# A change to a kernel

A Trainium2 kernel in Tile. Each change is traced through the code before it is run; then its result is given, and at the end why.

## The inputs

From the reference program:

~~~python
D_MODEL = 1024
BATCH = 1
SEQ = 256
DEPTH = 2
HEAD_DIM = 64
DIL_GROUPS = ((128, 1), (512, 4), (2048, 16))
HEADS_PER_DIL_GROUP = 4
N_HEADS_A = HEADS_PER_DIL_GROUP * len(DIL_GROUPS)
N_HEADS_B = 6
N_HEADS_C = 6
N_HEADS = N_HEADS_A + N_HEADS_B + N_HEADS_C
MIX_WIDTH = N_HEADS * HEAD_DIM
WIDTH_A = HEADS_PER_DIL_GROUP * HEAD_DIM
WIDTH_B = N_HEADS_B * HEAD_DIM
WIDTH_C = N_HEADS_C * HEAD_DIM
ROPE_DIM = HEAD_DIM // 4
ROPE_THETA = 500000.0
MOBA_BLOCK = 256
MOBA_TOPK = 3
MOBA_QCHUNK = 32
SB_QBLOCK = 128
D_FF = 4 * D_MODEL
N_BRANCHES = 3
NORM_EPS = 1e-6
IN_COLS = 3 * MIX_WIDTH + N_BRANCHES * D_MODEL
GRID_W = 64
CTX_LEN = 256
MIX_WIDTH_2 = D_MODEL
GROUP_WIDTH = MIX_WIDTH_2 // 2
N_Q_HEADS = GROUP_WIDTH // HEAD_DIM
N_KV_HEADS = N_Q_HEADS // 4
KV_WIDTH = N_KV_HEADS * HEAD_DIM
HYENA_WIDTH = GROUP_WIDTH
HYENA_ORDER = 2
HYENA_SHORT_CONV = 3
HYENA_EMB = 33
HYENA_HIDDEN = 64
HYENA_DECAY_TARGET = 1e-2
HYENA_SHORT_DECAY_PCT = 0.3
Q_BLOCK = 128
def setup_inputs(seed=0):
    out = dict(first_inputs(seed))
    for name, value in second_inputs(seed + 1).items():
        if name != "x":
            out[name + "_2"] = value
    return out
def setup_inputs(seed=0):
    import zlib
    import numpy as np
    out = dict(_drawn_inputs(seed))
    spreads = {}
    factors = {'glob_q_norm_2': 8.0,
     'glob_k_norm_2': 8.0,
     'hy_conv_b_2': 2.932,
     'win_q_norm_2': 8.0,
     'win_k_norm_2': 8.0,
     'win_sink_2': 8.0,
     'nat_q_norm_2': 8.0,
     'nat_k_norm_2': 8.0,
     'nat_rpb_2': 36.111}
    for name, (base, spread) in spreads.items():
        noise = np.random.default_rng([zlib.crc32(name.encode()), seed]).standard_normal(out[name].shape)
        drawn = base * np.exp(spread * noise) if base else spread * noise
        out[name] = jnp.asarray(drawn.astype(out[name].dtype))
    for name, factor in factors.items():
        out[name] = (out[name] * factor).astype(out[name].dtype)
    return out
~~~

## The kernel

This version passes the check below. Parts that the changes do not touch are left out, as marked.

~~~python
import math
from contextlib import ExitStack
import numpy as np
import concourse.bass as bass
import concourse.tile as tile
from concourse import mybir
F32 = mybir.dt.float32
F32R = mybir.dt.float32r
AF = mybir.ActivationFunctionType
ALU = mybir.AluOpType
PSUM = bass.MemoryType.PSUM
P = 128
T = 256
D = 1024
NCH = D // P
EPS = 1e-6
NEG = -1e30
def _rope1():
    inv = np.exp(np.float32(-math.log(500000.0)) * np.arange(0, 16, 2, dtype=np.float32) / np.float32(16)).astype(np.float32)
    ang = np.arange(T, dtype=np.float32)[:, None] * inv[None, :]
    cos, sin = np.cos(ang).T.astype(np.float32), np.sin(ang).T.astype(np.float32)
    c, s = np.ones((P, T), np.float32), np.zeros((P, T), np.float32)
    for h in (0, 64):
        c[h:h + 8], c[h + 8:h + 16] = cos, cos
        s[h:h + 8], s[h + 8:h + 16] = -sin, sin
    return c, s
# ... lines 27 to 31 left out
    add = lambda m: np.where(m, 0.0, NEG).astype(np.float32)
# ... lines 33 to 39 left out
    tri = -(kk[:, None] >= kk[None, :]).astype(np.float32)
# ... lines 41 to 51 left out
MAGIC = 12582912.0
SIN = [(-1.0) ** i / math.factorial(2 * i + 1) for i in range(10)]
TWO_PI = (6.28125, 0.0019353071795864769)
HYPOS = 33
SHUF8 = [i ^ 8 if i < 16 else i for i in range(32)]
QK_A = [("q", 0), ("q", 1), ("q", 2), ("q", 3), ("q", 4), ("q", 5), ("k", 0), ("k", 1), ("k", 2), ("k", 3), ("k", 4), ("k", 5)]
QK_B = [("q", 6), ("q", 7), ("k", 6), ("k", 7), ("q", 8), ("k", 8)]
QK_C = [("q", 9), ("q", 10), ("k", 9), ("k", 10), ("q", 11), ("k", 11)]
QK_ORDER = QK_A + QK_B + QK_C
GATE_ORDER = [b * 8 + 2 * i + j for i in range(4) for b in range(3) for j in range(2)]
HYPOS = 33
PERM = np.concatenate([np.arange(64) + 64 * h for p in range(4) for h in (p, p + 4)])
# ... lines 64 to 92 left out
    ft = np.concatenate([np.cos(th * t * 2 * j), np.cos(th * t * (2 * j + 1)), np.sin(th * t * 2 * j), np.sin(th * t * (2 * j + 1))], 1)
    ft[:, 256] = 0.0
    nyq = np.stack([np.cos(math.pi * t[:, 0]), 0 * t[:, 0]], 1)
    sh = t + 0.5
# ... lines 97 to 110 left out
def _fm_tiles(w):
    k, f = w.shape
    return w.reshape(k // P, P, f // P, P).transpose(2, 1, 0, 3).reshape(f // P, P, k)
def _tm_tiles(w, n):
    f = w.shape[1]
    return w.reshape(4, 2, P, f // n, n).transpose(3, 0, 2, 1, 4).reshape(4 * (f // n), P, 2 * n)
def _layout(inputs):
# ... lines 118 to 124 left out
        cols = np.concatenate([np.arange(P) + (0 if t == "q" else 1536) + P * i for t, i in QK_ORDER])
        qk.append(_fm_tiles(w[:, cols]))
        vv.append(_tm_tiles(w[:, 3072:4608], 384))
        cols = np.concatenate([np.arange(P) + 4608 + P * i for i in GATE_ORDER])
# ... lines 129 to 139 left out
    at = lambda names, sizes: dict(zip(names, np.cumsum((0,) + sizes)))
    off = at(("aq", "ak", "av", "hu", "ag", "hg"), (512, 128, 128, 1536, 512, 512))
    r = lambda t, n, p=False: off[t] + (PERM if p else np.arange(n))
    cols = np.concatenate([r("hu", 1536), r("ak", 256), r("aq", 512, True), r("ag", 512, True), r("hg", 512)])
    out["w2e"] = _fm_tiles(w[0][:, cols])
    off = at(("wq", "wk", "wv", "nq", "nk", "nv", "wg", "ng"), (512, 128, 128, 512, 512, 512, 512, 512))
    cols = np.concatenate([r("wk", 256), r("nk", 512), r("wq", 512, True), r("nq", 512), r("wg", 512, True), r("ng", 512)])
# ... lines 147 to 150 left out
    ada = a["w_ada_2"].reshape(2, NCH, P, 3072)
# ... lines 152 to 154 left out
    pair = lambda v: np.concatenate([v, v])[:, None]
# ... lines 156 to 172 left out
    ci = np.clip(cl[None, :] - cl[:, None] + 15, 0, 30)
    bias = np.where(ok[None], a["nat_rpb_2"][0][:, ri, ci], np.float32(NEG))
    out["rpb"] = bias.reshape(8, 2, P, T).transpose(0, 2, 1, 3).reshape(8, P, 2 * T)
    out.update(_C2)
    return {k: np.ascontiguousarray(v, dtype=np.float32) for k, v in out.items()}
class _K:
    NU = 52
    def __init__(self, tc, ctx, ins):
        self.tc, self.nc, self.ins = tc, tc.nc, ins
        pool = lambda n, **kw: ctx.enter_context(tc.tile_pool(name=n, bufs=1, **kw))
        self.res, self.wp, self.up, self.tp = pool("res"), pool("w"), pool("u"), pool("t")
        self.ps = pool("ps", space=PSUM)
    def psum(self, tag="mm"):
        return self.ps.tile([P, 512], F32, name="ps_" + tag, tag=tag, bufs={"mm": 3, "s": 3, "t": 1, "o": 1}[tag])
    def u(self, name, dtype=F32, shape=(P, 512)):
        return self.up.tile(list(shape), dtype, name=name, tag="u", bufs=self.NU)
    def pair(self, name):
        t = self.u(name, F32R)
        return t[:, :T], t[:, T:]
    def t2(self, name, dtype=F32, tag="q"):
        return self.tp.tile([P, 512], dtype, name=name, tag="t2" + tag, bufs={"a": 6, "q": 5, "h": 5}[tag])
    def t1(self, name, cols=T, tag="q"):
        if cols != T:
            return self.tp.tile([P, cols], F32, name=name, tag=f"t{cols}", bufs=24)
        return self.tp.tile([P, T], F32, name=name, tag="t1" + tag, bufs={"a": 2, "q": 6}[tag])
    def tmp(self, name, cols):
        return self.t1(name) if cols == T else self.t2(name)
    def load(self, src, name="c"):
        t = self.u(name)
        t = t[:src.shape[0], :src.shape[1]]
        self.nc.sync.dma_start(t, src)
        return t
    def table(self, after=()):
        ins = self.nc.scalar.preload_act_table_set("natural_log_exp_and_others")
        for i in after:
            self.tc.add_manual_dep(ins.ins, i.ins.name, mybir.DependencyInfo(mybir.DependencyClass.NoSync, mybir.DependencyReason.DATA),
                                   reason="behind the sigmoids")
    def split(self, hi, lo, v):
        self.nc.scalar.copy(hi, v)
        self.nc.vector.tensor_sub(lo, v, hi)
    def raw(self, src, n=1024):
        t = self.wp.tile([P, 1024], F32, name="raw", tag="raw", bufs=5)
        self.nc.sync.dma_start(t[:, :n], src)
        return t[:, :n]
    def weights(self, src, n=1024):
        raw = self.raw(src, n)
        hi = self.wp.tile([P, 1024], F32R, name="hi", tag="hi", bufs=3)
        lo = self.wp.tile([P, 1024], F32R, name="lo", tag="lo", bufs=3)
        self.split(hi[:, :n], lo[:, :n], raw)
        return hi, lo
    def mm3(self, out, w, x, start, stop):
        mm = self.nc.tensor.matmul
        (wh, wl), (xh, xl) = w, x
        mm(out, wh, xh, start=start, stop=False)
        mm(out, wh, xl, start=False, stop=False)
        mm(out, wl, xh, start=False, stop=stop)
    def fm(self, out, w, at, acts, start=True, stop=True):
        hi, lo = w
        n = len(acts)
        for c in range(n):
            s = slice((at + c) * P, (at + c + 1) * P)
            self.mm3(out, (hi[:, s], lo[:, s]), acts[c], start and c == 0, stop and c == n - 1)
    def tm(self, srcs, n, hs, emit):
        acc = {(i, t): self.psum("s" if i else "mm") for i in range(len(hs)) for t in range(2)}
        for c2, src in enumerate(srcs):
            hi, lo = self.weights(src, 2 * n)
            for (i, t), p in acc.items():
                s = slice(t * P, (t + 1) * P)
                for c in (2 * c2, 2 * c2 + 1):
                    cs = slice((c % 2) * n, (c % 2 + 1) * n)
                    xh, xl = hs[i][c]
                    self.mm3(p[:, :n], (xh[:, s], xl[:, s]), (hi[:, cs], lo[:, cs]), c == 0, c == NCH - 1)
        for (i, t), p in acc.items():
            emit(i, t, p[:, :n])
    def rsqrt(self, r, v, t):
        nc = self.nc
        nc.vector.tensor_scalar(t, v, EPS, None, op0=ALU.add)
        nc.scalar.activation(r, t, AF.Ln)
        nc.scalar.activation(r, r, AF.Exp, scale=-0.5)
        nc.vector.tensor_mul(t, t, r)
        nc.vector.scalar_tensor_tensor(t, t, -0.5, r, op0=ALU.mult, op1=ALU.mult)
        nc.vector.scalar_tensor_tensor(r, t, 1.5, r, op0=ALU.add, op1=ALU.mult)
    def square(self, acc, x, first):
        nc = self.nc
        if first:
            nc.scalar.activation(acc, x, AF.Square)
        else:
            sq = self.t1("sq")
            nc.scalar.activation(sq, x, AF.Square)
            nc.gpsimd.tensor_add(acc, acc, sq)
    def acc(self):
        return self.tp.tile([P, T], F32, name="acc", tag="acc", bufs=2)
    def rstd(self, acc):
        p = self.psum()
        self.nc.tensor.matmul(p[:, :T], self.mean, acc, start=True, stop=True)
        r = self.tp.tile([P, T], F32, name="rstd", tag="rstd", bufs=3)
        self.rsqrt(r, p[:, :T], self.t1("nt"))
        return r
    def sigmoids(self, pairs):
        nc = self.nc
        with self.tc.issue_after(self.last_exp.ins):
            done = [nc.scalar.activation(out, x, AF.Sigmoid) for out, x in pairs]
        self.table(done)
    def exp(self, *args, **kw):
        self.last_exp = self.nc.scalar.activation(*args, **kw)
    def exp_rows(self, sb, mn, scale, src=None):
        ls = self.t1("ls", 1)
        self.exp(sb, sb if src is None else src, AF.Exp, scale=scale, bias=mn, accum_out=ls)
        return ls
def _bc(ap, n):
    return ap[:, None, :].to_broadcast([P, n, ap.shape[-1]])
def _v3(t):
    return t.rearrange("p (a b) -> p a b", b=T)
def _half(half):
    return slice(half * 64, half * 64 + 64)
def block1(k, x, layers=(0, 1), fill=None):
    nc, ins = k.nc, k.ins
    g1 = k.res.tile([P, 40], F32, name="g1")
    nc.scalar.dma_start(g1, ins["g1"])
    acc = k.acc()
    for c in range(NCH):
        k.square(acc, x[c], c == 0)
    def gx(c, gi):
        g = g1[:, gi * 8 + c:gi * 8 + c + 1]
        hi, lo = k.pair("h")
        nc.scalar.activation(hi, x[c], AF.Copy, scale=g)
        nc.vector.scalar_tensor_tensor(lo, x[c], g, hi, op0=ALU.mult, op1=ALU.subtract)
        return hi, lo
    h = [gx(c, 2 * layers[0]) for c in range(NCH)]
    ct = [k.load(ins["c1"][:, 256 + 512 * i:768 + 512 * i], "c1") for i in range(5)]
    ropec, ropes = ct[0][:, :T], ct[0][:, T:]
    maska = (ct[1][:, :384], (ct[2], ct[3][:, :T]))
    maskb = (ct[1][:, 384:], (ct[3][:, T:],))
    maskc, tri = ct[4][:, :384], ct[4][:, 384:]
    for l in layers:
        rstd = rtok = None
        qkt, vt, oT = {}, {}, []
        def rstd_tok():
            p = k.psum()
            for t in range(2):
                nc.tensor.matmul(p[:, 2 * t:2 * t + 2], acc[:, t * P:(t + 1) * P], k.mean[:, :2], start=True, stop=True)
            r = k.t1("rtok", 4)
            k.rsqrt(r, p[:, :4], k.t1("ntok", 4))
            return r
        def qk_block(b, rope):
            nonlocal rstd, rtok
            p = k.psum()
            for f in range(2):
# ... lines 321 to 335 left out
        def v_group(n):
            def emit(i, t, p):
                v = k.u("v")[:, :384]
                nc.scalar.activation(v, p, AF.Copy, scale=rtok[:, 2 * t:2 * t + 1])
                vt[n, t] = v
            k.tm([ins["wv"][l, 4 * n + i] for i in range(4)], 384, [h], emit)
        def pv(o, head, half, pT, start, stop):
            n, off = divmod(head, 6)
            w = lambda t: vt[n, t][:, off * 64:off * 64 + 64]
            nc.tensor.matmul(o[_half(half), :T], w(0), pT[:, :T], start=start, stop=False)
            nc.tensor.matmul(o[_half(half), P:T], w(1), pT[:, T:T + P], start=False, stop=stop)
        def softmax_head(o, half, hs, masks):
            ps, ng = _half(half), len(hs)
            prob = []
# ... lines 350 to 382 left out
        def stick_head(o, half, hd):
# ... lines 384 to 395 left out
            nc.tensor.matmul(lp[:, :T], tri, e[:, :T], start=True, stop=False)
            nc.tensor.matmul(lp[:, P:T], k.neg1, e[:, T:T + P], start=False, stop=True)
            nc.tensor.matmul(lp[:, T:T + P], tri, e[:, T:T + P], start=True, stop=True)
            nc.vector.tensor_add(a, lp[:, :384], z)
            k.exp(a, a, AF.Exp)
            pv(o, hd, half, a, True, True)
        def head_pair(fn):
            o = k.psum("o")
            for half in range(2):
                fn(o, half)
            hi, lo = k.pair("oT")
            k.split(hi, lo, o[:, :T])
            oT.append((hi, lo))
        for b in range(6):
            qk_block(b, True)
        v_group(0)
        v_group(1)
        for p in range(2):
            head_pair(lambda o, half: softmax_head(o, half, [g * 4 + 2 * p + half for g in range(3)], maska))
        for b in range(6, 9):
            qk_block(b, True)
# ... lines 417 to 450 left out
        acc = k.acc()
# ... lines 452 to 458 left out
        for hf in range(2):
            u = []
            for b in range(8 * hf, 8 * hf + 8):
# ... lines 462 to 464 left out
                if rs2 is None:
                    rs2 = k.rstd(acc)
                    nc.vector.tensor_mul(rs2, rs2, rs2)
                    acc = k.acc()
                if fill:
                    fill(l, 1)
                r, uh, ul = k.t2("r"), k.u("uh", F32R), k.u("ul", F32R)
                nc.scalar.activation(r, p, AF.Relu)
                nc.vector.tensor_mul(r, r, r)
                k.split(uh, ul, r)
                for f in range(2):
                    s = slice(f * T, (f + 1) * T)
                    u.append((uh[:, s], ul[:, s]))
            if hf:
                h = []
                if fill:
                    fill(l, 2)
            for c in range(NCH):
                p = k.psum()
                for q in range(2):
                    k.fm(p[:, :T], k.weights(ins["wd"][l, 2 * hf + q, c]), 0, u[8 * q:8 * q + 8], q == 0, q == 1)
                t = k.t1("dn")
                nc.vector.tensor_mul(t, p[:, :T], rs2)
                nc.vector.tensor_add(x[c], x[c], t)
                if fill:
                    fill(l, 1)
                if hf:
                    if l != layers[-1]:
                        h.append(gx(c, 2 * l + 2))
                    k.square(acc, x[c], c == 0)
    rf = k.rstd(acc)
    for c in range(NCH):
        nc.vector.scalar_tensor_tensor(x[c], x[c], g1[:, 32 + c:33 + c], rf, op0=ALU.mult, op1=ALU.mult)
def ada(k):
    nc, ins, g2 = k.nc, k.ins, k.g2
    sc = k.res.tile([P, NCH, 2], F32, name="sc")
    e = k.res.tile([P, NCH, 2], F32, name="sce")
    b = k.res.tile([P, 2, 24], F32, name="bada")
    out = k.res.tile([P, 2, 24, 2], F32, name="adaT")
    nc.sync.dma_start(sc, ins["cond"])
    nc.sync.dma_start(b, ins["bada"])
    yield [(e, sc)]
    nc.vector.tensor_mul(sc, sc, e)
    groups = [[(l, s) for s in range(4)] for l in range(2)] + [[(l, s) for l in range(2) for s in (4, 5)]]
    for i, group in enumerate(groups):
        ps = k.psum("o")
        for c in range(NCH):
            raws = [k.raw(ins["wada"][i, c, :, 1024 * n:1024 * n + 1024]) for n in range(2)]
            for g in range(4):
                nc.tensor.matmul(ps[32 * g:32 * g + 2, :], sc[:, c, :], raws[g // 2][:, 512 * (g % 2):512 * (g % 2) + 512],
                                 start=c == 0, stop=c == NCH - 1)
            yield
        rows = k.t2("rows")
        nc.gpsimd.memset(rows, 0.0)
        tp = k.psum("o")
        for g in range(4):
            r = slice(32 * g, 32 * g + 2)
            nc.scalar.copy(rows[r, :], ps[r, :])
        for j in range(4):
            nc.tensor.transpose(tp[:, j * P:(j + 1) * P], rows[:, j * P:(j + 1) * P], k.ident)
        tv = tp.rearrange("p (a b) -> p a b", b=P)
        for g, (l, s) in enumerate(group):
            nc.vector.tensor_tensor(out[:, l, 4 * s:4 * s + 4, :], tv[:, :, 32 * g:32 * g + 2],
                                    b[:, l, 4 * s:4 * s + 4, None].to_broadcast([P, 4, 2]), op=ALU.add)
    for l in range(2):
        v = out[:, l, 8:16, :]
        nc.vector.tensor_scalar(v, v, 1.0, None, op0=ALU.add)
        nc.vector.tensor_tensor(v, v, g2[:, 8 * l:8 * l + 8, None].to_broadcast([P, 8, 2]), op=ALU.mult)
    k.ada = out
def hyena_spectra(k):
    nc, ins = k.nc, k.ins
    hz = k.load(ins["hz"], "hz")
    hm = k.load(ins["hm"], "hm")
    h = hz
    for i in range(2):
        ps = k.psum("s")
        nc.tensor.matmul(ps[:64, :T], hm[:HYPOS, :64] if i == 0 else hm[:, 64:128], h, start=True, stop=True)
        a = k.u("ha")[:64, :T]
        n = k.t1("hn")[:64]
# ... lines 544 to 546 left out
        for part in TWO_PI:
            nc.vector.scalar_tensor_tensor(a, n, -part, a, op0=ALU.mult, op1=ALU.add)
        t, p = k.t1("ht")[:64], k.u("hp")[:64, :T]
        nc.vector.tensor_mul(t, a, a)
        nc.vector.tensor_scalar(p, t, SIN[-1], SIN[-2], op0=ALU.mult, op1=ALU.add)
        for cf in SIN[-3::-1]:
            nc.vector.tensor_mul(p, p, t)
            nc.vector.tensor_scalar(p, p, cf, None, op0=ALU.add)
        nc.vector.tensor_mul(p, p, a)
        h = p
    ft = []
    for t in range(2):
        raw = k.raw(ins["hft"][:, 512 * t:512 * t + 512], 512)
        hi, lo = k.u("fth", F32R), k.u("ftl", F32R)
        k.split(hi, lo, raw)
        ft.append((hi, lo))
    ny = k.res.tile([P, 4], F32, name="ny")
    nyr = k.res.tile([P, 4], F32R, name="nyr")
    nc.sync.dma_start(ny, ins["hny"])
    nc.scalar.copy(nyr, ny)
    dec = [k.load(ins["dec"][:, 512 * i:512 * i + 512], "dec") for i in range(3)]
    spec = []
    for o in range(2):
        w3 = [k.load(ins["hw3"][:, 512 * (2 * o + d):512 * (2 * o + d) + 512], "w3") for d in range(2)]
        skip = k.load(ins["skip"][:, 512 * o:512 * o + 512], "skip")
        f = {}
        sq = k.t2("fsq", tag="h")
        for t in range(2):
            for d in range(2):
                ps = k.psum("s")
                nc.tensor.matmul(ps, h[:, t * P:(t + 1) * P], w3[d], start=True, stop=True)
                f[d, t] = k.u("f")
                nc.vector.tensor_mul(f[d, t], ps, dec[2 if (d, t) == (1, 0) else t])
                if (d, t) == (0, 0):
                    nc.scalar.activation(sq, f[d, t], AF.Square)
                else:
                    s2 = k.t2("fs2", tag="h")
                    nc.scalar.activation(s2, f[d, t], AF.Square)
                    nc.gpsimd.tensor_add(sq, sq, s2)
        ps = k.psum("s")
        nc.tensor.matmul(ps, k.ones, sq, start=True, stop=True)
        r = k.u("fr")
        k.rsqrt(r, ps, k.t2("fn", tag="h"))
        eo = {}
        for t in range(2):
            for i, op in enumerate((ALU.add, ALU.subtract)):
                v = k.t2("fv", tag="h")
                hi, lo = k.u("fh", F32R), k.u("fl", F32R)
                nc.vector.tensor_tensor(v, f[0, t], f[1, t], op=op)
                k.split(hi, lo, v)
                eo[i, t] = (hi, lo)
        sp = {}
        for m, name in enumerate(("Ae", "Ao", "Be", "Bo")):
            ps = k.psum("s")
            for t in range(2):
                s = slice(P * m, P * m + P)
                k.mm3(ps, (ft[t][0][:, s], ft[t][1][:, s]), eo[m // 2, t], t == 0, t == 1)
            sp[name] = k.u(name)
            nc.vector.tensor_mul(sp[name], ps, r)
            if m < 2:
                nc.gpsimd.tensor_add(sp[name], sp[name], skip)
        sp["Ny"] = k.u("Ny")
        nc.gpsimd.tensor_copy(sp["Ny"], sp["Ae"])
        ps = k.psum("s")
        for t in range(2):
            for i in range(2):
                nc.tensor.matmul(ps[:2, :], nyr[:, 2 * t:2 * t + 2], eo[0, t][i], start=t + i == 0, stop=t + i == 2)
        nc.vector.tensor_mul(sp["Ny"][:1], ps[:1, :], r[:1])
        nc.vector.tensor_add(sp["Ny"][:1], sp["Ny"][:1], skip[:1])
        spec.append(sp)
    return spec
def block2(k, x, adaT, spec):
    nc, ins, g2 = k.nc, k.ins, k.g2
    adc = lambda l, which, c, j: adaT[:, l, 8 * which + c, j:j + 1]
    gcol = {n: 16 + i for i, n in enumerate(("gq", "gk", "wq", "wk", "nq", "nk"))}
    sink, cwo = 22, 30
    g8 = k.res.tile([P, 22], F32, name="g8")
    nc.vector.tensor_scalar(g8, g2[:, :22], 0.125, None, op0=ALU.mult)
    nsink = k.res.tile([P, 8], F32, name="nsink")
    nc.vector.tensor_scalar(nsink, g2[:, sink:sink + 8], -1.0, None, op0=ALU.mult)
    rope2 = k.load(ins["rope2"], "rope2")
    rc, rs = rope2[:, :T], rope2[:, T:]
    def context():
        cx = []
        for c in range(0, NCH, 2):
            t = k.u("cx")
            nc.sync.dma_start(_v3(t), ins["ctx"][:, c:c + 2])
            cx += [t[:, :T], t[:, T:]]
        return cx
    def modnorm(xs, l, j):
        acc = k.acc()
        for c in range(NCH):
            k.square(acc, xs[c], c == 0)
        r = k.rstd(acc)
        h = []
        for c in range(NCH):
            t = k.t1("mt")
            nc.vector.scalar_tensor_tensor(t, xs[c], adc(l, 1, c, j), r, op0=ALU.mult, op1=ALU.mult)
            hi, lo = k.pair("h")
            sh = adc(l, 0, c, j)
            nc.scalar.activation(hi, t, AF.Identity, bias=sh)
            nc.vector.scalar_tensor_tensor(lo, t, sh, hi, op0=ALU.add, op1=ALU.subtract)
            h.append((hi, lo))
        return h
    def proj(src, b, hs):
        ws = [k.weights(src[2 * b + f]) for f in range(2)]
        out = []
        for h in hs:
            p = k.psum()
            for f in range(2):
                k.fm(p[:, f * T:(f + 1) * T], ws[f], 0, h)
            out.append(p)
        return out
    def qknorm(p, n, g, rope, eighth, out):
# ... lines 661 to 670 left out
        sh = k.tmp("qsh", n)
# ... lines 672 to 676 left out
    def silu_in(p):
        out = k.u("sg")
        nc.vector.tensor_copy(out, p)
        return out
    def silus(ps):
        es = [k.t2("se") for _ in ps]
        k.sigmoids(list(zip(es, ps)))
        for e, p in zip(es, ps):
            nc.vector.tensor_mul(p, p, e)
        return [p[:, i * T:(i + 1) * T] for p in ps for i in range(2)]
    def values(p):
        vf, out = k.t1("vf"), k.u("vt")
        nc.scalar.copy(vf, p)
        tp = k.psum()
        for t in range(2):
            nc.tensor.transpose(tp[:, t * P:(t + 1) * P], vf[:, t * P:(t + 1) * P], k.ident)
        nc.scalar.copy(out[:, :T], tp[:, :T])
        return [out[:, :P], out[:, P:T]]
    def attend(o, half, q, keys, vs, mask=None, sc=None):
        ps = _half(half)
        nk = sum(a.shape[-1] for a in keys)
        n0 = keys[0].shape[-1] if mask is not None else 0
        nt = nk // P
        pT = [k.t2("pT", tag="a") for _ in range(nt // 2)]
        for t in range(2):
            sp = k.psum("s")
            at = 0
            for a in keys:
                n = a.shape[-1]
                nc.tensor.matmul(sp[:, at:at + n], q[ps, t * P:(t + 1) * P], a[ps], start=True, stop=True)
                at += n
            sb = k.t2("p", tag="a")
            mn = k.t1("mn", 1)
            nc.vector.tensor_reduce(mn, sp[:, n0:nk], mybir.AxisListType.X, ALU.max, negate=True)
            if sc is not None:
                nc.vector.tensor_tensor(mn, mn, nsink[:, sc:sc + 1], op=ALU.min)
            if mask is not None:
                m2 = k.t1("mn", 1)
                nc.vector.tensor_tensor_reduce(out=sb[:, :n0], in0=sp[:, :n0], in1=mask[:, t * T:t * T + n0], scale=-1.0, scalar=mn,
                                               op0=ALU.add, op1=ALU.min, accum_out=m2)
                mn = m2
            ls = k.exp_rows(sb[:, n0:nk], mn, 1.0, sp[:, n0:nk])
            if mask is not None:
                l2 = k.exp_rows(sb[:, :n0], mn, -1.0)
                nc.vector.tensor_add(ls, ls, l2)
            if sc is not None:
                es = k.t1("es", 1)
                nc.scalar.activation(es, g2[:, sink + sc:sink + sc + 1], AF.Exp, bias=mn)
                nc.vector.tensor_add(ls, ls, es)
            nc.vector.reciprocal(ls, ls)
            nc.vector.tensor_scalar(sb[:, :nk], sb[:, :nk], ls, None, op0=ALU.mult)
            tp = k.psum("t")
            for i in range(nt):
                nc.tensor.transpose(tp[:, i * P:(i + 1) * P], sb[:, i * P:(i + 1) * P], k.ident)
            for i in range(nt // 2):
                nc.scalar.copy(_v3(pT[i])[:, :, t * P:(t + 1) * P], tp[:, i * T:(i + 1) * T].rearrange("p (a b) -> p a b", b=P))
        for i in range(nt):
            nc.tensor.matmul(o[ps, :T], vs[i][:, :64], _v3(pT[i // 2])[:, i % 2, :], start=i == 0, stop=i == nt - 1)
    def attend_pairs(fn, out):
        for i in range(2):
            os_ = k.u("os")
            for f in range(2):
                o = k.psum("o")
                for half in range(2):
                    fn(o, 2 * i + f, half)
                nc.scalar.copy(os_[:, f * T:(f + 1) * T], o[:, :T])
                out.append(os_[:, f * T:(f + 1) * T])
    def gated(o, sg, out):
        y = k.t1("y")
        nc.vector.tensor_mul(y, o, sg)
        hi, lo = k.pair("y")
        k.split(hi, lo, y)
        out.append((hi, lo))
    def project_out(l, ys, js, xs):
        for c in range(NCH):
            w = k.weights(ins["wo2"][l, c])
            for y, j, xx in zip(ys, js, xs):
                p = k.psum()
                k.fm(p[:, :T], w, 0, y)
                nc.vector.scalar_tensor_tensor(xx[c], p[:, :T], adc(l, 2, c, j), xx[c], op0=ALU.mult, op1=ALU.add)
    def tables():
        fw, gi = (k.u("fwh", F32R), k.u("fwl", F32R)), [(k.u("gih", F32R), k.u("gil", F32R)) for _ in range(2)]
        k.split(*fw, k.raw(ins["hfw"], 512))
        raw = k.raw(ins["hgi"])
        for i in range(2):
            k.split(*gi[i], raw[:, 512 * i:512 * i + 512])
        return fw, gi
    hs = [modnorm(context(), 0, 1), modnorm(x, 0, 0)]
    vs, qs, sg, os_ = [], [[], []], [[], []], [[], []]
    for s, p in enumerate(proj(ins["w2e"], 6, hs)):
        if s == 0:
            kt = k.u("kall")
        qknorm(p[:, :T], T, "gk", s == 1, False, kt[:, s * T:(s + 1) * T])
        vs += values(p[:, T:])
    for b in range(2):
        for s, p in enumerate(proj(ins["w2e"], 7 + b, hs)):
            q = k.u("q")
            qknorm(p, 512, "gq", s == 1, True, q)
# ... lines 775 to 778 left out
    parts = {}
    def hyena_in(b):
        for s, p in enumerate(proj(ins["w2e"], b, hs)):
            dst = k.u("part")
            parts[s, b // 2, b % 2] = dst
            for f in range(2):
                ch = 2 * b + f
                w = lambda i: g2[:, cwo + 4 * ch + i:cwo + 4 * ch + i + 1]
                a, q = dst[:, f * T:(f + 1) * T], p[:, f * T:(f + 1) * T]
                nc.scalar.activation(a, q, AF.Identity, scale=w(1), bias=w(3))
                nc.vector.scalar_tensor_tensor(a[:, 1:], q[:, :T - 1], w(0), a[:, 1:], op0=ALU.mult, op1=ALU.add)
                nc.vector.scalar_tensor_tensor(a[:, :T - 1], q[:, 1:], w(2), a[:, :T - 1], op0=ALU.mult, op1=ALU.add)
    def hyena_conv(s, o):
        A = spec[o]
        sides = []
        for op in (ALU.add, ALU.subtract):
            e = k.t2("he", tag="h")
            for i in range(2):
                z = _v3(parts[s, o, i])
                nc.vector.tensor_tensor(e[:, i * T:(i + 1) * T].rearrange("p (a b) -> p a b", a=2), z[:, :, :P], z[:, :, 255:127:-1], op=op)
            tp = k.psum()
            for c in range(4):
                nc.tensor.transpose(tp[:, c * P:(c + 1) * P], e[:, c * P:(c + 1) * P], k.ident)
            eh, el = k.t2("eh", F32R, "h"), k.t2("el", F32R, "h")
            k.split(eh, el, tp)
            sides.append((eh, el))
        Y = []
        for cols, ms in ((((0, 0), (1, 2)), (A["Ae"], A["Be"], A["Ny"])), (((1, 3), (0, 1)), (A["Ao"], A["Bo"], A["Ao"]))):
            zp = []
            for side, col in cols:
                q = k.psum("s")
                w = slice(P * col, P * col + P)
                k.mm3(q, (fw[0][:, w], fw[1][:, w]), sides[side], True, True)
                zp.append(q)
            for m0, m1, op in ((ms[0], ms[1], ALU.subtract), (ms[1], ms[2], ALU.add)):
                t0, t1 = k.t2("h0", tag="h"), k.t2("h1", tag="h")
                nc.vector.tensor_mul(t0, zp[0], m0)
                nc.vector.tensor_mul(t1, zp[1], m1)
                nc.gpsimd.tensor_tensor(t0, t0, t1, op=op)
                yh, yl = k.u("Yh", F32R), k.u("Yl", F32R)
                k.split(yh, yl, t0)
                Y.append((yh, yl))
        for i in range(2):
            out = k.psum()
            for c in (2 * i, 2 * i + 1):
                w = slice(c * P, c * P + P)
                for n, (yh, yl) in enumerate(Y):
                    gh, gl = gi[n // 2]
                    g = slice(T * (n % 2), T * (n % 2) + T)
                    k.mm3(out[:, (c % 2) * T:(c % 2) * T + T], (yh[:, w], yl[:, w]), (gh[:, g], gl[:, g]), n == 0, n == 3)
            nc.vector.tensor_mul(parts[s, o + 1, i], out, parts[s, o + 1, i])
    for b in range(4):
        hyena_in(b)
    fw, gi = tables()
    for s in range(2):
        hyena_conv(s, 0)
    for b in (4, 5):
        hyena_in(b)
    for s in range(2):
        hyena_conv(s, 1)
    for b in range(4):
        for s, p in enumerate(proj(ins["w2e"], 9 + b, hs)):
            sg[s].append(silu_in(p))
    sg = [silus(v) for v in sg]
    ys = [[], []]
    for s in range(2):
        for c in range(4):
            gated(os_[s][c], sg[s][c], ys[s])
        for c in range(4):
            gated(parts[s, 2, c // 2][:, (c % 2) * T:(c % 2) * T + T], sg[s][4 + c], ys[s])
    cx = context()
    project_out(0, ys, (1, 0), (cx, x))
    hs = [modnorm(cx, 1, 1), modnorm(x, 1, 0)]
    hx = hs[1:]
    band = k.load(ins["band"], "band")
    kw, vw = k.u("kw"), [None, None]
    for s, p in enumerate(proj(ins["w2o"], 0, hs)):
        qknorm(p[:, :T], T, "wk", s == 1, False, kw[:, (1 - s) * T:(2 - s) * T])
        vw[1 - s] = values(p[:, T:])
    vw = vw[0] + vw[1]
    q, sg, os_ = [], [], []
    def queries(b0, g, eighth):
        for b in range(2):
            p, = proj(ins["w2o"], b0 + b, hx)
            t = k.u("q")
            qknorm(p, 512, g, eighth, True, t)
            q.extend([t[:, :T], t[:, T:]])
# ... lines 866 to 873 left out
    def emit(s, t, p):
        vn[s, t] = k.u("vn")
        nc.scalar.copy(vn[s, t], p)
    k.tm([ins["w2v"][i] for i in range(4)], 512, hs, emit)
    def neighbours(o, pr, half):
        h = 2 * pr + half
        bias = k.load(ins["rpb"][h], "rpb")
        f = slice((pr % 2) * T, (pr % 2 + 1) * T)
        attend(o, half, q[4 + pr], [kn[pr // 2, s][:, f] for s in (1, 0)],
               [vn[s, t][:, h * 64:h * 64 + 64] for s in (1, 0) for t in range(2)], bias)
    attend_pairs(neighbours, os_)
    for b in range(4):
        p, = proj(ins["w2o"], 7 + b, hx)
        sg.append(silu_in(p))
    sg = silus(sg)
    ys = []
# ... lines 890 to 892 left out
def _program(tc, ins, out, stop=7):
    nc = tc.nc
    with ExitStack() as ctx:
        k = _K(tc, ctx, ins)
        k.table()
        x = [k.res.tile([P, T], F32, name=f"x{c}") for c in range(NCH)]
        for c in range(NCH):
            nc.scalar.dma_start(x[c], ins["x"][:, c])
        im = k.res.tile([P, 2 * P], F32, name="im")
        nc.scalar.dma_start(im, ins["c1"][:, :2 * P])
        k.ident, k.mean = im[:, :P], im[:, P:]
        k.neg1 = k.res.tile([P, P], F32, name="neg1")
        nc.gpsimd.memset(k.neg1, -1.0)
        got = {}
        bo = k.res.tile([P, 2 * P], F32, name="bo")
        k.g2 = k.res.tile([P, 78], F32, name="g2")
        k.blk, k.ones = bo[:, :P], bo[:, P:]
        steps = ada(k)
        def fill(l, at):
            if at == 0:
                if l == 0:
                    nc.sync.dma_start(bo, ins["blk"])
                    nc.sync.dma_start(k.g2, ins["g2"])
                return next(steps) if l == 0 else []
            if at == 1:
                next(steps, None)
            if (l, at) == (1, 2):
                for _ in steps:
                    pass
                got["spec"] = hyena_spectra(k)
        if stop & 3:
            block1(k, x, [l for l in range(2) if stop >> l & 1], fill if stop & 4 else None)
        if stop & 4:
            if not stop & 2:
                k.last_exp = nc.scalar.activation(k.neg1[:, :1], k.neg1[:, :1], AF.Copy)
                k.sigmoids(fill(0, 0))
                fill(1, 2)
            block2(k, x, k.ada, got["spec"])
        for c in range(NCH):
            nc.scalar.dma_start(out[:, c], x[c])
def kernel(**inputs):
    import concourse.bacc as bacc
    from concourse.bass_utils import run_bass_kernel_spmd
    arrays = _layout(inputs)
    nc = bacc.Bacc("TRN2", target_bir_lowering=False, num_devices=1)
    ins = {n: nc.dram_tensor(n, a.shape, mybir.dt.from_np(a.dtype), kind="ExternalInput").ap() for n, a in arrays.items()}
    out = nc.dram_tensor("out_0_dram", (P, NCH, T), F32, kind="ExternalOutput").ap()
    with tile.TileContext(nc) as tc:
        _program(tc, ins, out)
    r = run_bass_kernel_spmd(nc, [arrays], core_ids=[0])
    got = np.asarray(r.results[0]["out_0_dram"])
    return np.ascontiguousarray(got.transpose(2, 1, 0)).reshape(1, T, D)
~~~

## The check

Each version is built for the chip and then run in the instruction-level simulator with its race detector on. The run must end, and the outputs must be finite and agree with the reference within bounds. A version can fail by a data race, a semaphore race, a deadlock, NaN or inf, wrong values, a read of memory that it has not written, or a refusal by the build. The simulator fills memory that was never written with NaN and refuses most reads of bytes that still belong to an earlier tile. Tile gives a tile its slot at its first write; tiles of one tag take their slots in the order in which the code first writes them, while other ready work may be reordered; a deadlock over slots is found when the kernel is built.

## Change 1, to the kernel above

~~~diff
--- before.py
+++ after.py
@@ -176,7 +176,7 @@
     out.update(_C2)
     return {k: np.ascontiguousarray(v, dtype=np.float32) for k, v in out.items()}
 class _K:
-    NU = 52
+    NU = {"u": 36, "v": 16}
     def __init__(self, tc, ctx, ins):
         self.tc, self.nc, self.ins = tc, tc.nc, ins
         pool = lambda n, **kw: ctx.enter_context(tc.tile_pool(name=n, bufs=1, **kw))
@@ -184,10 +184,10 @@
         self.ps = pool("ps", space=PSUM)
     def psum(self, tag="mm"):
         return self.ps.tile([P, 512], F32, name="ps_" + tag, tag=tag, bufs={"mm": 3, "s": 3, "t": 1, "o": 1}[tag])
-    def u(self, name, dtype=F32, shape=(P, 512)):
-        return self.up.tile(list(shape), dtype, name=name, tag="u", bufs=self.NU)
-    def pair(self, name):
-        t = self.u(name, F32R)
+    def u(self, name, dtype=F32, tag="u"):
+        return self.up.tile([P, 512], dtype, name=name, tag=tag, bufs=self.NU[tag])
+    def pair(self, name, tag="u"):
+        t = self.u(name, F32R, tag)
         return t[:, :T], t[:, T:]
     def t2(self, name, dtype=F32, tag="q"):
         return self.tp.tile([P, 512], dtype, name=name, tag="t2" + tag, bufs={"a": 6, "q": 5, "h": 5}[tag])
@@ -197,8 +197,8 @@
         return self.tp.tile([P, T], F32, name=name, tag="t1" + tag, bufs={"a": 2, "q": 6}[tag])
     def tmp(self, name, cols):
         return self.t1(name) if cols == T else self.t2(name)
-    def load(self, src, name="c"):
-        t = self.u(name)
+    def load(self, src, name="c", tag="u"):
+        t = self.u(name, tag=tag)
         t = t[:src.shape[0], :src.shape[1]]
         self.nc.sync.dma_start(t, src)
         return t
@@ -299,14 +299,14 @@
         nc.vector.scalar_tensor_tensor(lo, x[c], g, hi, op0=ALU.mult, op1=ALU.subtract)
         return hi, lo
     h = [gx(c, 2 * layers[0]) for c in range(NCH)]
-    ct = [k.load(ins["c1"][:, 256 + 512 * i:768 + 512 * i], "c1") for i in range(5)]
-    ropec, ropes = ct[0][:, :T], ct[0][:, T:]
-    maska = (ct[1][:, :384], (ct[2], ct[3][:, :T]))
-    maskb = (ct[1][:, 384:], (ct[3][:, T:],))
-    maskc, tri = ct[4][:, :384], ct[4][:, 384:]
     for l in layers:
         rstd = rtok = None
         qkt, vt, oT = {}, {}, []
+        ct = [k.load(ins["c1"][:, 256 + 512 * i:768 + 512 * i], "c1") for i in range(5)]
+        ropec, ropes = ct[0][:, :T], ct[0][:, T:]
+        maska = (ct[1][:, :384], (ct[2], ct[3][:, :T]))
+        maskb = (ct[1][:, 384:], (ct[3][:, T:],))
+        maskc, tri = ct[4][:, :384], ct[4][:, 384:]
         def rstd_tok():
             p = k.psum()
             for t in range(2):
@@ -403,7 +403,7 @@
             o = k.psum("o")
             for half in range(2):
                 fn(o, half)
-            hi, lo = k.pair("oT")
+            hi, lo = k.pair("oT", "v")
             k.split(hi, lo, o[:, :T])
             oT.append((hi, lo))
         for b in range(6):
@@ -468,7 +468,7 @@
                     acc = k.acc()
                 if fill:
                     fill(l, 1)
-                r, uh, ul = k.t2("r"), k.u("uh", F32R), k.u("ul", F32R)
+                r, uh, ul = k.t2("r"), k.u("uh", F32R, "vu"[hf]), k.u("ul", F32R, "vu"[hf])
                 nc.scalar.activation(r, p, AF.Relu)
                 nc.vector.tensor_mul(r, r, r)
                 k.split(uh, ul, r)
@@ -477,8 +477,6 @@
                     u.append((uh[:, s], ul[:, s]))
             if hf:
                 h = []
-                if fill:
-                    fill(l, 2)
             for c in range(NCH):
                 p = k.psum()
                 for q in range(2):
@@ -492,6 +490,8 @@
                     if l != layers[-1]:
                         h.append(gx(c, 2 * l + 2))
                     k.square(acc, x[c], c == 0)
+    if fill:
+        fill(1, 3)
     rf = k.rstd(acc)
     for c in range(NCH):
         nc.vector.scalar_tensor_tensor(x[c], x[c], g1[:, 32 + c:33 + c], rf, op0=ALU.mult, op1=ALU.mult)
@@ -513,7 +513,8 @@
             for g in range(4):
                 nc.tensor.matmul(ps[32 * g:32 * g + 2, :], sc[:, c, :], raws[g // 2][:, 512 * (g % 2):512 * (g % 2) + 512],
                                  start=c == 0, stop=c == NCH - 1)
-            yield
+            if c < NCH - 1:
+                yield
         rows = k.t2("rows")
         nc.gpsimd.memset(rows, 0.0)
         tp = k.psum("o")
@@ -526,12 +527,13 @@
         for g, (l, s) in enumerate(group):
             nc.vector.tensor_tensor(out[:, l, 4 * s:4 * s + 4, :], tv[:, :, 32 * g:32 * g + 2],
                                     b[:, l, 4 * s:4 * s + 4, None].to_broadcast([P, 4, 2]), op=ALU.add)
+        yield
     for l in range(2):
         v = out[:, l, 8:16, :]
         nc.vector.tensor_scalar(v, v, 1.0, None, op0=ALU.add)
         nc.vector.tensor_tensor(v, v, g2[:, 8 * l:8 * l + 8, None].to_broadcast([P, 8, 2]), op=ALU.mult)
     k.ada = out
-def hyena_spectra(k):
+def hyena_spectra(k, spec):
     nc, ins = k.nc, k.ins
     hz = k.load(ins["hz"], "hz")
     hm = k.load(ins["hm"], "hm")
@@ -554,6 +556,7 @@
             nc.vector.tensor_scalar(p, p, cf, None, op0=ALU.add)
         nc.vector.tensor_mul(p, p, a)
         h = p
+        yield
     ft = []
     for t in range(2):
         raw = k.raw(ins["hft"][:, 512 * t:512 * t + 512], 512)
@@ -565,7 +568,7 @@
     nc.sync.dma_start(ny, ins["hny"])
     nc.scalar.copy(nyr, ny)
     dec = [k.load(ins["dec"][:, 512 * i:512 * i + 512], "dec") for i in range(3)]
-    spec = []
+    yield
     for o in range(2):
         w3 = [k.load(ins["hw3"][:, 512 * (2 * o + d):512 * (2 * o + d) + 512], "w3") for d in range(2)]
         skip = k.load(ins["skip"][:, 512 * o:512 * o + 512], "skip")
@@ -583,41 +586,70 @@
                     s2 = k.t2("fs2", tag="h")
                     nc.scalar.activation(s2, f[d, t], AF.Square)
                     nc.gpsimd.tensor_add(sq, sq, s2)
+                yield
         ps = k.psum("s")
         nc.tensor.matmul(ps, k.ones, sq, start=True, stop=True)
         r = k.u("fr")
         k.rsqrt(r, ps, k.t2("fn", tag="h"))
-        eo = {}
-        for t in range(2):
-            for i, op in enumerate((ALU.add, ALU.subtract)):
+        yield
+        for i, op in enumerate((ALU.add, ALU.subtract)):
+            eo = []
+            for t in range(2):
                 v = k.t2("fv", tag="h")
                 hi, lo = k.u("fh", F32R), k.u("fl", F32R)
                 nc.vector.tensor_tensor(v, f[0, t], f[1, t], op=op)
                 k.split(hi, lo, v)
-                eo[i, t] = (hi, lo)
-        sp = {}
-        for m, name in enumerate(("Ae", "Ao", "Be", "Bo")):
-            ps = k.psum("s")
-            for t in range(2):
-                s = slice(P * m, P * m + P)
-                k.mm3(ps, (ft[t][0][:, s], ft[t][1][:, s]), eo[m // 2, t], t == 0, t == 1)
-            sp[name] = k.u(name)
-            nc.vector.tensor_mul(sp[name], ps, r)
-            if m < 2:
-                nc.gpsimd.tensor_add(sp[name], sp[name], skip)
-        sp["Ny"] = k.u("Ny")
-        nc.gpsimd.tensor_copy(sp["Ny"], sp["Ae"])
-        ps = k.psum("s")
-        for t in range(2):
-            for i in range(2):
-                nc.tensor.matmul(ps[:2, :], nyr[:, 2 * t:2 * t + 2], eo[0, t][i], start=t + i == 0, stop=t + i == 2)
-        nc.vector.tensor_mul(sp["Ny"][:1], ps[:1, :], r[:1])
-        nc.vector.tensor_add(sp["Ny"][:1], sp["Ny"][:1], skip[:1])
-        spec.append(sp)
-    return spec
-def block2(k, x, adaT, spec):
+                eo.append((hi, lo))
+                yield
+            for m in range(2):
+                ps = k.psum("s")
+                for t in range(2):
+                    s = slice(P * (2 * i + m), P * (2 * i + m) + P)
+                    k.mm3(ps, (ft[t][0][:, s], ft[t][1][:, s]), eo[t], t == 0, t == 1)
+                sp = k.t2("sp", tag="h")
+                nc.vector.tensor_mul(sp, ps, r)
+                if i == 0:
+                    nc.gpsimd.tensor_add(sp, sp, skip)
+                nc.sync.dma_start(spec[o][:, 2 * i + m, :], sp)
+                if i + m == 0:
+                    ny = k.t2("Ny", tag="h")
+                    nc.gpsimd.tensor_copy(ny, sp)
+                    ps = k.psum("s")
+                    for t in range(2):
+                        for part in range(2):
+                            nc.tensor.matmul(ps[:2, :], nyr[:, 2 * t:2 * t + 2], eo[t][part], start=t + part == 0, stop=t + part == 2)
+                    nc.vector.tensor_mul(ny[:1], ps[:1, :], r[:1])
+                    nc.vector.tensor_add(ny[:1], ny[:1], skip[:1])
+                    nc.sync.dma_start(spec[o][:, 4, :], ny)
+                yield
+def context(k):
+    nc, ins = k.nc, k.ins
+    cx = []
+    for c in range(0, NCH, 2):
+        t = k.u("cx")
+        nc.sync.dma_start(_v3(t), ins["ctx"][:, c:c + 2])
+        cx += [t[:, :T], t[:, T:]]
+    return cx
+def modnorm(k, xs, l, j):
+    nc = k.nc
+    adc = lambda which, c: k.ada[:, l, 8 * which + c, j:j + 1]
+    acc = k.acc()
+    for c in range(NCH):
+        k.square(acc, xs[c], c == 0)
+    r = k.rstd(acc)
+    h = []
+    for c in range(NCH):
+        t = k.t1("mt")
+        nc.vector.scalar_tensor_tensor(t, xs[c], adc(1, c), r, op0=ALU.mult, op1=ALU.mult)
+        hi, lo = k.pair("h")
+        sh = adc(0, c)
+        nc.scalar.activation(hi, t, AF.Identity, bias=sh)
+        nc.vector.scalar_tensor_tensor(lo, t, sh, hi, op0=ALU.add, op1=ALU.subtract)
+        h.append((hi, lo))
+    return h
+def block2(k, x, spec):
     nc, ins, g2 = k.nc, k.ins, k.g2
-    adc = lambda l, which, c, j: adaT[:, l, 8 * which + c, j:j + 1]
+    adc = lambda l, which, c, j: k.ada[:, l, 8 * which + c, j:j + 1]
     gcol = {n: 16 + i for i, n in enumerate(("gq", "gk", "wq", "wk", "nq", "nk"))}
     sink, cwo = 22, 30
     g8 = k.res.tile([P, 22], F32, name="g8")
@@ -626,28 +658,6 @@
     nc.vector.tensor_scalar(nsink, g2[:, sink:sink + 8], -1.0, None, op0=ALU.mult)
     rope2 = k.load(ins["rope2"], "rope2")
     rc, rs = rope2[:, :T], rope2[:, T:]
-    def context():
-        cx = []
-        for c in range(0, NCH, 2):
-            t = k.u("cx")
-            nc.sync.dma_start(_v3(t), ins["ctx"][:, c:c + 2])
-            cx += [t[:, :T], t[:, T:]]
-        return cx
-    def modnorm(xs, l, j):
-        acc = k.acc()
-        for c in range(NCH):
-            k.square(acc, xs[c], c == 0)
-        r = k.rstd(acc)
-        h = []
-        for c in range(NCH):
-            t = k.t1("mt")
-            nc.vector.scalar_tensor_tensor(t, xs[c], adc(l, 1, c, j), r, op0=ALU.mult, op1=ALU.mult)
-            hi, lo = k.pair("h")
-            sh = adc(l, 0, c, j)
-            nc.scalar.activation(hi, t, AF.Identity, bias=sh)
-            nc.vector.scalar_tensor_tensor(lo, t, sh, hi, op0=ALU.add, op1=ALU.subtract)
-            h.append((hi, lo))
-        return h
     def proj(src, b, hs):
         ws = [k.weights(src[2 * b + f]) for f in range(2)]
         out = []
@@ -734,7 +744,7 @@
             nc.tensor.matmul(o[ps, :T], vs[i][:, :64], _v3(pT[i // 2])[:, i % 2, :], start=i == 0, stop=i == nt - 1)
     def attend_pairs(fn, out):
         for i in range(2):
-            os_ = k.u("os")
+            os_ = k.u("os", tag="v")
             for f in range(2):
                 o = k.psum("o")
                 for half in range(2):
@@ -761,7 +771,7 @@
         for i in range(2):
             k.split(*gi[i], raw[:, 512 * i:512 * i + 512])
         return fw, gi
-    hs = [modnorm(context(), 0, 1), modnorm(x, 0, 0)]
+    hs = [k.hc, modnorm(k, x, 0, 0)]
     vs, qs, sg, os_ = [], [[], []], [[], []], [[], []]
     for s, p in enumerate(proj(ins["w2e"], 6, hs)):
         if s == 0:
@@ -789,21 +799,21 @@
                 nc.vector.scalar_tensor_tensor(a[:, 1:], q[:, :T - 1], w(0), a[:, 1:], op0=ALU.mult, op1=ALU.add)
                 nc.vector.scalar_tensor_tensor(a[:, :T - 1], q[:, 1:], w(2), a[:, :T - 1], op0=ALU.mult, op1=ALU.add)
     def hyena_conv(s, o):
-        A = spec[o]
+        Ae, Ao, Be, Bo, Ny = sp[o]
         sides = []
         for op in (ALU.add, ALU.subtract):
             e = k.t2("he", tag="h")
             for i in range(2):
                 z = _v3(parts[s, o, i])
                 nc.vector.tensor_tensor(e[:, i * T:(i + 1) * T].rearrange("p (a b) -> p a b", a=2), z[:, :, :P], z[:, :, 255:127:-1], op=op)
-            tp = k.psum()
+            tp = k.psum("t")
             for c in range(4):
                 nc.tensor.transpose(tp[:, c * P:(c + 1) * P], e[:, c * P:(c + 1) * P], k.ident)
             eh, el = k.t2("eh", F32R, "h"), k.t2("el", F32R, "h")
             k.split(eh, el, tp)
             sides.append((eh, el))
         Y = []
-        for cols, ms in ((((0, 0), (1, 2)), (A["Ae"], A["Be"], A["Ny"])), (((1, 3), (0, 1)), (A["Ao"], A["Bo"], A["Ao"]))):
+        for cols, ms in ((((0, 0), (1, 2)), (Ae, Be, Ny)), (((1, 3), (0, 1)), (Ao, Bo, Ao))):
             zp = []
             for side, col in cols:
                 q = k.psum("s")
@@ -819,7 +829,7 @@
                 k.split(yh, yl, t0)
                 Y.append((yh, yl))
         for i in range(2):
-            out = k.psum()
+            out = k.psum("o")
             for c in (2 * i, 2 * i + 1):
                 w = slice(c * P, c * P + P)
                 for n, (yh, yl) in enumerate(Y):
@@ -830,12 +840,14 @@
     for b in range(4):
         hyena_in(b)
     fw, gi = tables()
-    for s in range(2):
-        hyena_conv(s, 0)
-    for b in (4, 5):
-        hyena_in(b)
-    for s in range(2):
-        hyena_conv(s, 1)
+    sp = []
+    for o in range(2):
+        sp.append([k.load(spec[o][:, i, :], "spec") for i in range(5)])
+        for s in range(2):
+            hyena_conv(s, o)
+        if o == 0:
+            for b in (4, 5):
+                hyena_in(b)
     for b in range(4):
         for s, p in enumerate(proj(ins["w2e"], 9 + b, hs)):
             sg[s].append(silu_in(p))
@@ -846,9 +858,9 @@
             gated(os_[s][c], sg[s][c], ys[s])
         for c in range(4):
             gated(parts[s, 2, c // 2][:, (c % 2) * T:(c % 2) * T + T], sg[s][4 + c], ys[s])
-    cx = context()
+    cx = context(k)
     project_out(0, ys, (1, 0), (cx, x))
-    hs = [modnorm(cx, 1, 1), modnorm(x, 1, 0)]
+    hs = [modnorm(k, cx, 1, 1), modnorm(k, x, 1, 0)]
     hx = hs[1:]
     band = k.load(ins["band"], "band")
     kw, vw = k.u("kw"), [None, None]
@@ -877,7 +889,7 @@
     k.tm([ins["w2v"][i] for i in range(4)], 512, hs, emit)
     def neighbours(o, pr, half):
         h = 2 * pr + half
-        bias = k.load(ins["rpb"][h], "rpb")
+        bias = k.load(ins["rpb"][h], "rpb", "v")
         f = slice((pr % 2) * T, (pr % 2 + 1) * T)
         attend(o, half, q[4 + pr], [kn[pr // 2, s][:, f] for s in (1, 0)],
                [vn[s, t][:, h * 64:h * 64 + 64] for s in (1, 0) for t in range(2)], bias)
@@ -903,31 +915,43 @@
         k.ident, k.mean = im[:, :P], im[:, P:]
         k.neg1 = k.res.tile([P, P], F32, name="neg1")
         nc.gpsimd.memset(k.neg1, -1.0)
-        got = {}
         bo = k.res.tile([P, 2 * P], F32, name="bo")
         k.g2 = k.res.tile([P, 78], F32, name="g2")
         k.blk, k.ones = bo[:, :P], bo[:, P:]
-        steps = ada(k)
+        dp = ctx.enter_context(tc.tile_pool(name="dp", bufs=1, space=bass.MemoryType.DRAM))
+        spec = [dp.tile([P, 5, 512], F32, name=f"spec{o}") for o in range(2)]
+        steps, more = ada(k), hyena_spectra(k, spec)
+        calls = 0
+        def rest():
+            yield from steps
+            k.hc = modnorm(k, context(k), 0, 1)
+            yield from more
         def fill(l, at):
+            nonlocal calls
             if at == 0:
                 if l == 0:
                     nc.sync.dma_start(bo, ins["blk"])
                     nc.sync.dma_start(k.g2, ins["g2"])
                 return next(steps) if l == 0 else []
             if at == 1:
-                next(steps, None)
-            if (l, at) == (1, 2):
-                for _ in steps:
+                calls += 1
+                if l == 1:
+                    next(left, None)
+                else:
+                    for _ in range(2):
+                        next(more if calls <= 16 else steps, None)
+            if (l, at) == (1, 3):
+                for _ in left:
                     pass
-                got["spec"] = hyena_spectra(k)
+        left = rest()
         if stop & 3:
             block1(k, x, [l for l in range(2) if stop >> l & 1], fill if stop & 4 else None)
         if stop & 4:
             if not stop & 2:
                 k.last_exp = nc.scalar.activation(k.neg1[:, :1], k.neg1[:, :1], AF.Copy)
                 k.sigmoids(fill(0, 0))
-                fill(1, 2)
-            block2(k, x, k.ada, got["spec"])
+                fill(1, 3)
+            block2(k, x, spec)
         for c in range(NCH):
             nc.scalar.dma_start(out[:, c], x[c])
 def kernel(**inputs):
~~~

### Trace

1. Hunks in order.
- `NU`: tag "u" drops from 52 to 36 slots; a new tag "v" has 16; both [128,512] fp32, 2 KiB each.
- `u`, `pair`, `load` take a tag.
- The five `ct` loads move into the layer loop ("u").
- `oT` pairs go to "v".
- `uh`/`ul` go to "v" for hf=0, "u" for hf=1.
- `fill(l, 2)` is removed; `fill(1, 3)` comes after the layers.
- `ada`: the eighth yield of a group moves behind the PSUM "o" evacuation.
- `hyena_spectra` becomes a generator; `sp`, `Ny` use "t2h" (5 slots) and go by DMA to DRAM `spec[o]`, [128,5,512].
- `context`, `modnorm` become top-level; `k.hc` is built in `rest()`.
- `os_` and `rpb` go to "v".
- `hyena_conv`: `tp` to PSUM "t", `out` to PSUM "o"; spectra reload as five "u" tiles per order.
- `_program`: DRAM pool, `calls`, `rest`, new `fill`.

2. Space. 36+16 = 52 slots, the same SBUF total. PSUM stays 3+3+1+1 = 8 banks.

3. Generator schedule. Per layer the printed `fill(l, 1)` calls are 8+8 for each hf, 32 in all. Lines 417 to 458 and the partly omitted helpers are not printed; any further calls there are unseen. Yields of `more`: 2+1, then per order 4+1+2×(2+2) = 13, total 29. Calls 1 to 16 give 32 steps, so `more` ends at call 15, within hf=0. `steps` has 24 yields after the first; calls 17 to 28 consume them, call 29 runs the tail and sets `k.ada`. In layer 1 the first `next(left)` builds `k.hc`, with `k.ada` already set.

4. Does the spectra work fit "u" in layer 0, hf=0? Live: `h` 8, since hf=1 still reads it. Spectra peak in order 0: `hp` 1, `ft` 4, `dec` 3, `skip` 1, `f` 4, `fr` 1, `eo` 4, with `w3` 2 at most: 20. Sum 28, below 36. The 16 `uh`/`ul` fill "v" exactly; the `oT` pairs must be finished, and no printed MLP line reads them.

5. PSUM between yields. In `hyena_spectra` each "s" tile is read before its yield. In `ada` the "o" tile `ps` stays open across yields, but the MLP uses only "mm". `tp = k.psum("o")` is first written after the copies out of `ps`, because it transposes `rows`. One slot suffices.

6. The name `ny`. The fp32 `ny` is read once by `nc.scalar.copy(nyr, ny)` before the rebinding to the "t2h" tile; the matmuls use `nyr`. "t2h" holds `sp` and `Ny` together, 2 of 5. Index `2 * i + m` gives Ae, Ao, Be, Bo at 0 to 3, Ny at 4, matching `Ae, Ao, Be, Bo, Ny = sp[o]`. The DMA of `sp` is traced after the `skip` add. All five planes are written before `block2` loads them.

7. Where does layer 1's first `fill(1, 1)` fall? After `rs2 = k.rstd(acc)`, the square of `rs2`, and `acc = k.acc()`. That MLP `acc` is first written only at hf=1 by `k.square(acc, x[c], c == 0)`. `modnorm` takes another "acc" tile, written earlier; slots come at first write. The earlier `acc` has had its last read in `k.rstd`, so 2 slots hold. "rstd" has 3 slots: `rs2` and `r` fit. PSUM "mm": `p` is open plus the one in `k.rstd`, 2 of 3. "u": `h` 8, `cx` 4, `hc` 8 = 20. At hf=1: `h` 8, `hc` 8, `uh`/`ul` 16 = 32, at most 36; the last layer makes no `gx` tiles. In layer 0, hf=1: 8+16 = 24, then `gx` adds 8 after `h` dies. This closes.

8. Layer attention in "u": `h` 8, `ct` 5, then `qkt` and `vt`. Group A has 6 blocks and 4 value tiles; even with hi/lo copies that is 8+5+12+4 = 29. The old version held the same with `oT` under 52, so that bound does not help, but the printed count stays below 36.

9. `block2`, Hyena phase, "u" count. Long-lived: `rope2` 1 (`rc`, `rs` serve `qknorm` in the second layer), `hs` 16 (read again by `hyena_in(4,5)` and by `proj(ins["w2e"], 9 + b, hs)`). That is 17. `kall`, `vt`, `q` die with attention; `os_` sits in "v". `hyena_in(0..3)` writes 8 `part` tiles: 25. `tables()` writes `fw` 2 and `gi` 4: 31. `sp[0]` loads 5: 36. The tag is full.

10. Can `hyena_conv(0, 0)` now obtain `yh, yl = k.u("Yh", F32R), k.u("Yl", F32R)`? It needs 8 tiles live together, since the `out` matmuls read all four `Y` pairs for both i. What can be released first?
- `parts[0,0,0]` and `parts[0,0,1]`: last read in the `sides` loop, so 2 slots free.
- `parts[1,0,0]` and `parts[1,0,1]`: last read in the `sides` loop of `hyena_conv(1, 0)`. That loop writes `he`, `eh`, `el` in "t2h", which are first written in code order, after all `h0`/`h1` tiles of `hyena_conv(0, 0)`.
- `parts[s,1,*]`: updated after the `out` matmuls, live.
- `sp[0]`: read again by s=1; `fw`, `gi` are read through order 1; `hs`, `rope2` later still.

11. Running it. The first `Y` pair takes the 2 free slots. The second pair waits for a "u" slot. "t2h" state: `eh`/`el` of both sides, 4 tiles, are read by the `mm3` of both `cols` groups. The second group needs PSUM "s": `zp` of group 1 holds 2 of 3 until its second pair of multiplies. Group 2's first `q` takes the third bank and reads `sides[1]`; its second needs another bank.

12. A check of step 11 against the passing code: `t0`, `t1` need 2 slots with 4 held of 5. `sides[1]` is read by `(1, 2)` in group 1 and `(1, 3)` in group 2, the third bank; after that its 2 slots free. So `t0`/`t1` wait for that, then proceed with 3 slots. Pair 1: `t0`, `t1` written, split into the 2 free "u" slots, both released. Pair 2: `t0`, `t1` written, `zp` of group 1 released, `t1` released, `t0` stuck waiting for `Yh`. Group 2's second `mm3` runs and `sides[0]` frees: "t2h" holds 1. Pairs 3 and 4 write `t0`, `t1`; their `t0` stick too: 3 held, 2 free.

13. With 2 free slots, can s=1's `sides` loop release its parts? It writes `he` (add), then `eh`, `el` after the transposes release `he`: 3+2 = 5. The subtract `he` finds no slot: `eh`/`el` need the group matmuls, whose side 1 requires this `he`, and the side-0 pair is read last by `(0, 1)`, which needs a third and fourth "s" bank behind multiplies that need "t2h" slots. So `parts[1,0,*]` stay held. Even their release gives only 4 of the 8 `Y` slots. Required: 36−4+8 = 40 against 36. `sp[0]` frees only through s=1 multiplies, which have no "t2h" slot. The `Y` pair 1 cannot release before the `out` matmuls, which need all four pairs.

14. Remaining places. PSUM "t" and "o" in `hyena_conv` are each read before reuse. "v" in the second layer holds `os_` 4 and `rpb` 8 at most, within 16.

15. Weighing. Steps 3 to 8 close. Steps 9 to 13 show a slot cycle on "u" in `hyena_conv(0, 0)` on every schedule: 17+8+6+5 = 36 held, 2 releasable, 8 needed. It rests on printed lines. Such a cycle is found at build, before any value or race fault could show. The forecast is a deadlock over slots.

Verdict before the run: it deadlocks (chance of passing: 4 in 100).

### Result

The version deadlocked.

~~~text
DeadlockException: Deadlock detected!
Tile ps_o_12942 (needed by I-12943, InstMatmult from kernel.py::226) is waiting for a slot of tag 'o' of pool 'ps' (bufs=1); all of that tag's slots are held by ps_o_12916.
Tile Yh_12886 (needed by I-12888, InstTensorCopy from kernel.py::211) is waiting for a slot of tag 'u' of pool 'u' (bufs=36); all of that tag's slots are held by Yh_12877, Yl_12878, fwh_12814, fwl_12815, gih_12816, gih_12818, gil_12817, gil_12819, h_11282, h_11287, h_11292, h_11297, h_11302, h_11307, h_11312, h_11317, h_9112, h_9117, h_9122, h_9127, h_9132, h_9137, h_9142, h_9147, part_12435, part_12559, part_12676, part_12683, part_12800, part_12807, rope2_11245, spec_12830, spec_12832, spec_12834, spec_12836, spec_12838.
Tile hi_13618 (needed by I-13620, InstTensorCopy from kernel.py::211) is waiting for a slot of tag 'hi' (without tag= or offset=, a tile's tag is its name) of pool 'w' (bufs=3); all of that tag's slots are held by hi_13222, hi_13228, hi_13612.
Tile he_12980 (needed by I-12981, InstTensorTensor from kernel.py::808) is waiting for a slot of tag 't2h' of pool 't' (bufs=5); all of that tag's slots are held by eh_12976, el_12977, h0_12881, h0_12898, h0_12907.
Tile raw_13952 (needed by I-13953, InstDMACopy from kernel.py::215) is waiting for a slot of tag 'raw' (without tag= or offset=, a tile's tag is its name) of pool 'w' (bufs=5); all of that tag's slots are held by raw_13616, raw_13724, raw_13730, raw_13838, raw_13844.
Tile ps_mm_13281 (needed by I-13282, InstMatmult from kernel.py::226) is waiting for a slot of tag 'mm' of pool 'ps' (bufs=3); all of that tag's slots are held by ps_mm_13108, ps_mm_13157, ps_mm_13232.
If the tiles on a line above must be live at the same time, raise bufs= for their tag or give some of them another tag.
  line 964, in kernel: with tile.TileContext(nc) as tc:
~~~

## Trying a fix

Steps 9 to 13 already found this: the `u` line of the message holds 36 tiles, 16 `h`, 6 `part`, 6 table tiles, 5 `spec`, `rope2`, `Yh_12877` and `Yl_12878`, while `Yh_12886` waits. Tag "v" has room for `Y` beside 4 `os_`.

~~~diff
--- before.py
+++ after.py
@@ -826,5 +826,5 @@
                 nc.vector.tensor_mul(t1, zp[1], m1)
                 nc.gpsimd.tensor_tensor(t0, t0, t1, op=op)
-                yh, yl = k.u("Yh", F32R), k.u("Yl", F32R)
+                yh, yl = k.u("Yh", F32R, "v"), k.u("Yl", F32R, "v")
                 k.split(yh, yl, t0)
                 Y.append((yh, yl))
~~~

"u" then needs 17+8+6+5 = 36 in order 0 and again 36 in order 1, exactly its slots; "v" needs 4 `os_` and 8 `Y`, 12 of 16. The later phases count 33 in "u" at most, partly on left-out lines that likely add nothing. No space is added. The tight total and the DRAM round trip of the spectra, not yet simulated, are the remaining risks. Chance of passing: 86 in 100.

The patched version passed the check.

The patched version passed, so the slot cycle is gone and no second fault showed in the simulator; it was not run on a chip. The patch cures the fault and keeps the whole change. The 4 `os_` counted beside `Y`, and so the 12 of 16 in the forecast, rest partly on left-out lines. If they hold, 4 "v" slots stay free, so the next call's third `Y` pair must wait for this call's `out` matmuls.

## Why change 1 failed

The rule comes from the code: the `out` matmuls run over `enumerate(Y)`, so all four pairs, 8 tiles, are live together, and no pair can leave before the last one is written. After the first two `part` tiles go, 34+8 = 42 exceeds 36; releasing the s=1 parts as well would still leave 40. The same line passed before the change because "u" had 52 slots.

On a chip. The build stops while the instructions are being ordered, so no program exists and nothing reaches a chip.

The trace in hindsight. Steps 9 to 13 decided it: the count 17+8+6+5 = 36, the first `Y` pair in the place of the two freed `part` tiles, and the "t2h" state that keeps the s=1 parts held. Step 3's call count, step 4's release of `oT`, step 8's 29 and step 9's release of `kall`, `vt` and `q` rested on left-out lines. The holder list bears out step 9, and the pass of the patched version fits the others without giving their exact counts.

To carry over. When a change lowers the `bufs` of a shared tag, count at each phase the long-lived tiles plus every group that one consumer needs all at once, and check whether the reads that would free a slot depend on another tag that the stalled tiles fill.
